# Transformer block with stick-breaking, dilated and differential attention, gates and MLP

A Trainium2 kernel in Tile, and a series of changes to it. Each change is traced through the code, then its result is given.

The kernel walks a list of `items`, each a group of TensorE matmuls into a PSUM bank (two for the first item) whose result is evacuated at the start of the next item. `fill` loads weights by DMA into `raw` buffers or, for `own` loads, `s` slots, and `split_next` splits each into a rounded high part on ScalarE and a remainder on VectorE, so that matmuls over pairs keep precision. Between items and half-way through them `step` advances generators for the attention heads (`sb_head`, `dil_head`, `da_block`), admitted by `gap` and by a budget of PSUM banks. Most intermediate tiles share the tag `s` with `NSLOT` = 42 slots, and attention banks share the tag `at` with 6. Tile orders the engines by the tiles they read and write, and gives the slots of a tag in the order in which the code first writes its tiles.

## The inputs

The reference program's inputs, by name, type and shape:

~~~text
x: float32 [1, 512, 1024]
p: float32 [1, 1, 512, 256]
w_in: float32 [1, 1024, 10752]
da_lambda: float32 [1, 4, 64]
da_norm: float32 [1, 128]
w_branch_da: float32 [1, 512, 1024]
w_branch_sb: float32 [1, 512, 1024]
w_branch_dil: float32 [1, 512, 1024]
w_out: float32 [1, 1024, 1024]
ln1_g: float32 [1, 1024]
ln1_b: float32 [1, 1024]
w_up: float32 [1, 1024, 4096]
w_down: float32 [1, 4096, 1024]
w_ple_gate: float32 [1, 1024, 1024]
w_ple: float32 [1, 256, 1024]
ln2_g: float32 [1, 1024]
ln2_b: float32 [1, 1024]
rel_bias: float32 [32, 16]
~~~

## The kernel

This version passes the check below. Parts that the changes do not touch are left out, as marked.

~~~python
import math
from collections import deque
from contextlib import ExitStack
import numpy as np
import concourse.bass as bass
from concourse import mybir
from concourse.masks import make_identity
F32 = mybir.dt.float32
F32R = mybir.dt.float32r
BF16 = mybir.dt.bfloat16
AF = mybir.ActivationFunctionType
OP = mybir.AluOpType
S = 512
D = 1024
P = 128
FF = 4096
ALPHA = 2.0 ** 0.25
EPS = 1e-5
LAM_INIT = 0.8 - 0.6 * math.exp(0.0)
NEG = -1.0e30
REL_BUCKETS = 32
REL_MAX_DIST = 2048
OFF = {}
_o = 0
for _n, _s in (("da_q", 512), ("da_k", 512), ("da_v", 512), ("sb_q", 512), ("sb_k", 512),
               ("sb_v", 512), ("dl_q", 1536), ("dl_k", 1536), ("dl_v", 1536), ("gate", 3072)):
    OFF[_n] = _o
    _o += _s
def main_order():
    o = [("T", "sb_q", 0), ("T", "sb_k", 0), ("T", "sb_q", 1), ("T", "sb_k", 1), ("V", "sb_v", 0)]
    for j in (2, 3):
        o += [("T", "sb_q", j), ("T", "sb_k", j)]
    for h in range(4):
        for g in range(3):
            o += [("T", "dl_q", 4 * g + h), ("T", "dl_k", 4 * g + h)]
            if h == 1:
                o += [("V", "dl_v", g)]
    for h in range(4):
        o += [("T", "da_q", h), ("T", "da_k", h)]
        if h == 1:
            o += [("V", "da_v", 0)]
    for j in range(8):
        for i in range(3):
            o += [("T", "gate", 8 * i + j)]
    return o
def trunk(tc, a, out):
    nc = tc.nc
    es = ExitStack()
    with es:
        big = es.enter_context(tc.tile_pool(name="big", bufs=64))
        ring = es.enter_context(tc.tile_pool(name="ring", bufs=1))
        one = es.enter_context(tc.tile_pool(name="one", bufs=1))
        psum = es.enter_context(tc.tile_pool(name="psum", bufs=1, space=bass.MemoryType.PSUM))
        dram = es.enter_context(tc.tile_pool(name="dram", bufs=1, space=bass.MemoryType.DRAM))
        nc.scalar.preload_act_table_set("natural_log_exp_and_others")
        NSLOT = 42
        uid = [0]
        def nm(s):
            uid[0] += 1
            return f"{s}_{uid[0]}"
        def slot(name, dt=F32):
            return big.tile([P, 512], dt, name=nm(name), tag="s", bufs=NSLOT)
        def small(name, n):
            return one.tile([P, n], F32, name=nm(name), tag=f"sm{n}", bufs=12 if n < 8 else 8)
        def mm_bank():
            return psum.tile([P, 512], F32, name=nm("mm"), tag="mm", bufs=2)
        def at_bank():
            return psum.tile([P, 512], F32, name=nm("at"), tag="at", bufs=6)
        def mm3(ps, wh, wl, xh, xl, start, stop):
            nc.tensor.matmul(ps, wh, xh, start=start, stop=False, skip_group_check=True)
            nc.tensor.matmul(ps, wh, xl, start=False, stop=False, skip_group_check=True)
            nc.tensor.matmul(ps, wl, xh, start=False, stop=stop, skip_group_check=True)
        flip = [0]
        def cp(o, i):
            flip[0] ^= 1
            if flip[0]:
                nc.scalar.copy(o, i)
            else:
                nc.vector.tensor_copy(o, i)
        def split_psum(ps, name, scale=1.0):
            h = slot(name + "h", F32R)
            lo = slot(name + "l", F32R)
            nc.scalar.activation(h, ps, AF.Copy, scale=scale)
            nc.vector.scalar_tensor_tensor(lo, ps, scale, h.bitcast(F32), op0=OP.mult, op1=OP.subtract)
            return h, lo
        def sub_hi(o, ps, sc, hi):
            nc.vector.scalar_tensor_tensor(o, ps, sc, hi.bitcast(F32), op0=OP.mult, op1=OP.subtract)
        A, B = slice(0, 64), slice(64, 128)
        def evac_stacked(ps, name, sc):
            ta, tb = slot(name + "a", F32R), slot(name + "b", F32R)
            nc.scalar.activation(ta[A], ps[A], AF.Copy, scale=sc)
            nc.scalar.activation(tb[B], ps[B], AF.Copy, scale=sc)
            sub_hi(ta[B], ps[A], sc, ta[A])
            sub_hi(tb[A], ps[B], sc, tb[B])
            return ta, tb
        def evac_twice(ps, name, sc):
# ... lines 97 to 101 left out
            sub_hi(lb[B], ps[B], sc, tb[B])
            nc.scalar.copy(ta[B], ta[A].bitcast(F32))
            nc.vector.tensor_copy(la[B], la[A].bitcast(F32))
            nc.scalar.copy(tb[A], tb[B].bitcast(F32))
            nc.vector.tensor_copy(lb[A], lb[B].bitcast(F32))
            return (ta, la), (tb, lb)
        def mm_pair(ps, st, tw, side, cs, cm, start, stop):
            hi, lo = tw[side]
            nc.tensor.matmul(ps, st[side][:, cs], hi[:, cm], start=start, stop=False, skip_group_check=True)
            nc.tensor.matmul(ps, st[side][:, cs], lo[:, cm], start=False, stop=stop, skip_group_check=True)
        RING, RAW, NSUM = 7, 4, 3
        ORDERED, AHEAD = 17, 4
        loads, sums, chunks, placed = [], [], [], []
        st = {"dma": 0, "sum": 0, "split": 0, "most": 4}
        def load(src, w, own=False):
            s = {"src": src, "w": w, "uses": 0, "own": own}
            loads.append(s)
            return s
        def total(s1, s2):
            s = {"of": (s1, s2), "w": s1["w"], "uses": 0}
            s1["uses"] += 1
            s2["uses"] += 1
            sums.append(s)
            return s
        def chunk_of(s):
            c = {"from": s, "w": s["w"]}
            s["uses"] += 1
            chunks.append(c)
            return c
        def chunk(src, w):
            return chunk_of(load(src, w))
        def fill():
            while st["dma"] < min(len(loads), st["most"]):
                s = loads[st["dma"]]
                if not s["own"]:
                    if len(placed) >= RAW and placed[-RAW]["uses"]:
                        break
                    placed.append(s)
                if s["own"]:
                    s["raw"] = slot("rawx")[:, :s["w"]]
                else:
                    r = ring.tile([P, 1024], F32, name=nm("raw"), tag="raw", bufs=RAW)
                    s["raw"] = r[:, :s["w"]]
                if 0 < st["dma"] < ORDERED:
                    with tc.issue_after(st["load"]):
                        i = nc.sync.dma_start(s["raw"], s["src"])
                else:
                    i = nc.sync.dma_start(s["raw"], s["src"])
                st["load"] = getattr(i, "ins", i)
                if st["dma"] == AHEAD:
                    tc.add_manual_dep(st["load"], st["cast"].name, mybir.DependencyInfo(
                        mybir.DependencyClass.Sync, mybir.DependencyReason.DATA), reason="first loads alone")
                st["dma"] += 1
                add()
            add()
        def add():
            while st["sum"] < len(sums) and (st["sum"] < NSUM or sums[st["sum"] - NSUM]["uses"] == 0):
                s = sums[st["sum"]]
                if any("raw" not in x for x in s["of"]):
                    break
                r = ring.tile([P, 1024], F32, name=nm("wsum"), tag="wsum", bufs=NSUM)
                s["raw"] = r[:, :s["w"]]
                nc.vector.tensor_add(s["raw"], s["of"][0]["raw"], s["of"][1]["raw"])
                for x in s["of"]:
                    x["uses"] -= 1
                st["sum"] += 1
        tie = []
        def issue_split():
            with ExitStack() as ties:
                for i in tie:
                    ties.enter_context(tc.issue_after(i))
                split_next()
        def split_next():
            c = chunks[st["split"]]
            w = c["w"]
            if c.get("dst") is None:
                h = ring.tile([P, 1024], F32R, name=nm("wh"), tag="wh", bufs=RING)
                lo = ring.tile([P, 1024], F32R, name=nm("wl"), tag="wl", bufs=RING)
                parts = [(h[:, :w], lo[:, :w], 0, w)]
                c["h"], c["l"] = parts[0][:2]
            else:
                parts = c["dst"]
            for h, lo, a0, a1 in parts:
                raw = c["from"]["raw"][:, a0:a1]
                cast = nc.scalar.copy(h, raw)
                if st["split"] == 0:
                    st["cast"], st["most"] = getattr(cast, "ins", cast), 1 << 30
                i = nc.vector.tensor_sub(lo, raw, h.bitcast(F32))
                st["low"] = getattr(i, "ins", i)
            c["from"]["uses"] -= 1
            st["split"] += 1
        def pump(limit, most=2):
            n = 0
            while n < most and st["split"] < len(chunks) and st["split"] < limit + RING:
                fill()
                issue_split()
                n += 1
            fill()
        items = []
        def item(cs, mm, ev, need=None, bank=None):
            items.append({"c": cs, "mm": mm, "ev": ev, "need": need, "bank": bank})
        xhT = one.tile([P, 8, 512], F32R, name="xhT", tag="XH", bufs=1)
        xlT = one.tile([P, 8, 512], F32R, name="xlT", tag="XL", bufs=1)
# ... lines 205 to 207 left out
        def x_chunk(k):
            c = chunk_of(load(xt[:, k, :], 512, True))
            c["dst"] = [(xh[k], xl[k], 0, 512)]
            c["h"] = None
        T = {}
        V = {}
        gate_raw = {}
        scale = {"da_q": 0.125, "sb_q": 0.125, "dl_q": 128.0 ** -0.5}
        def t_item(nt, name, j):
            w = a["wt"][nt - 2]
            cs = [chunk(w.rearrange("p k m -> p (k m)"), 1024)]
            def mm(ps):
                c = cs[0]
                for k in range(8):
                    s = slice(k * P, k * P + P)
                    mm3(ps, c["h"][:, s], c["l"][:, s], xh[k], xl[k], k == 0, k == 7)
                    if k == 3:
                        yield
            item(cs, mm, t_evac(name, j))
        def t_evac(name, j):
            def ev(ps):
                sc = scale.get(name, 1.0)
                if name in ("sb_k", "da_q"):
                    T[name, j] = evac_stacked(ps, name, sc)
                elif name in ("sb_q", "da_k"):
                    T[name, j] = evac_twice(ps, name, sc)
                elif name == "gate":
                    t = slot("graw")
                    cp(t, ps)
# ... lines 237 to 250 left out
        def first_item():
            w = a["w0"].rearrange("p k m -> p (k m)")
            cs = {}
            for k in range(8):
                x_chunk(k)
                if k in (0, 1, 3, 5, 7):
                    n = 256 if k in (0, 7) else 512
                    c = chunk_of(load(w[:, 256 * k:256 * k + n], n, True))
                    for i in range(n // 256):
                        cs[k + i] = (c, 256 * i)
            def mm(ps):
                for k in range(8):
                    c, o = cs[k]
                    for i, (m, x) in enumerate((("h", xh), ("l", xh), ("h", xl))):
                        for t in range(2):
                            nc.tensor.matmul(ps[t], c[m][:, o + t * P:o + t * P + P], x[k], start=k == 0 and i == 0,
                                             stop=k == 7 and i == 2, skip_group_check=True)
            def ev(ps):
                for t in range(2):
                    t_evac(*order[t][1:])(ps[t])
            item([cs[k][0] for k in (0, 1, 3, 5, 7)], mm, ev, bank=lambda: (at_bank(), at_bank()))
        def v_items(nv, name, g):
            cs = [chunk(a["wv"][nv, c].rearrange("p k n -> p (k n)"), 1024) for c in range(4)]
# ... lines 274 to 318 left out
        def gate_sig(i, j):
            t = gate_raw.pop(8 * i + j)
            with tc.issue_after(last_exp[0]):
                nc.scalar.activation(t, t, AF.Sigmoid)
            sg[i, j] = t
# ... lines 324 to 332 left out
                def mm(ps, i=i):
                    c = c2 if i == 2 else c1
                    for k in range(4):
                        s = slice(((i % 2) * 4 + k) * P, ((i % 2) * 4 + k) * P + P)
                        h, lo = oTs[4 * i + k]
                        mm3(ps, c["h"][:, s], c["l"][:, s], h, lo, k == 0, k == 3)
# ... lines 339 to 356 left out
        LEAD = 2
# ... lines 358 to 375 left out
        def ln_consts(g, b):
            for n in (g, b):
                t = [slot(n) for _ in range(2)]
                for h in range(2):
                    src = a[n]
                    nc.gpsimd.dma_start(t[h], bass.AP(tensor=src.tensor, offset=src.offset + 512 * h,
                                                      ap=[[0, P], [1, 512]]))
                lnc[n] = t
        def layer_norm(ts, g, b, fin):
            s6 = one.tile([P, 2, 6], F32, name=nm("bn6"), tag="bn6", bufs=3)
# ... lines 386 to 394 left out
            for h in range(2):
                nc.vector.scalar_tensor_tensor(ts[h], ts[h], r, lnc[b][h], op0=OP.mult, op1=OP.add)
                fin(h, ts[h])
        def layer_norm_act(ts, sm, g, b, fin):
            sq = small("lsq", 2)
            junk = slot("junk")
# ... lines 401 to 410 left out
            def rest():
                for h in range(2):
                    nc.vector.scalar_tensor_tensor(ts[h], ts[h], r, lnc[b][h], op0=OP.mult, op1=OP.add)
                    fin(h, ts[h])
            return rest
        xn = {}
        def load_xn(tt):
            for h in range(2):
                t = slot("xn")
                nc.gpsimd.dma_start(t, a["xn"][:, tt, 512 * h:512 * h + 512])
                xn[tt, h] = t
# ... lines 422 to 426 left out
                    def mm(ps, tt=tt, cs=cs):
                        for k in range(8):
                            c = cs[k // 2]
                            s = slice((k % 2) * 512, (k % 2) * 512 + 512)
                            h, lo = merged[k]
                            q = slice(tt * P, tt * P + P)
                            nc.tensor.matmul(ps, h[:, q], c["h"][:, s], start=k == 0, stop=False)
                            nc.tensor.matmul(ps, h[:, q], c["l"][:, s], start=False, stop=False)
                            nc.tensor.matmul(ps, lo[:, q], c["h"][:, s], start=False, stop=k == 7)
                    def ev(ps, tt=tt, half=half):
                        y = xn.pop((tt, half))
                        nc.vector.scalar_tensor_tensor(y, y, ALPHA, ps, op0=OP.mult, op1=OP.add)
                        x1[tt, half] = y
                        if half:
                            pending.append(ln1_gen(tt))
                    item(cs if tt == 3 else [], mm, ev, need=cs)
        def ln1_gen(tt):
            def fin(h, t):
                pass
# ... lines 446 to 448 left out
            if not x1T:
                bh = one.tile([P, 8, 512], F32R, name="x1hT", tag="XH", bufs=1)
                bl = one.tile([P, 8, 512], F32R, name="x1lT", tag="XL", bufs=1)
# ... lines 452 to 469 left out
                    def mm(ps, tt=tt, half=half):
                        c = cs[half]
                        for k in range(2):
                            s = slice(k * 512, k * 512 + 512)
                            q = slice(tt * P, tt * P + P)
                            h, lo = pTs[k]
                            nc.tensor.matmul(ps, h[:, q], c["h"][:, s], start=k == 0, stop=False)
                            nc.tensor.matmul(ps, h[:, q], c["l"][:, s], start=False, stop=False)
                            nc.tensor.matmul(ps, lo[:, q], c["h"][:, s], start=False, stop=k == 1)
                    def ev(ps, tt=tt, half=half):
                        t = slot("ple")
                        cp(t, ps)
                        ple[tt, half] = t
# ... lines 483 to 487 left out
                    def mm(ps, tt=tt, cs=cs):
                        for k in range(8):
                            c = cs[k // 2]
                            s = slice((k % 2) * 512, (k % 2) * 512 + 512)
                            q = slice(tt * P, tt * P + P)
                            nc.tensor.matmul(ps, x1T[k][:, q], c["h"][:, s], start=k == 0, stop=False)
                            nc.tensor.matmul(ps, x1T[k][:, q], c["l"][:, s], start=False, stop=False)
                            nc.tensor.matmul(ps, x1Tl[k][:, q], c["h"][:, s], start=False, stop=k == 7)
                    def ev(ps, tt=tt, half=half):
                        g = slot("sg2")
                        nc.scalar.activation(g, ps, AF.Sigmoid)
                        nc.vector.tensor_mul(g, g, ple.pop((tt, half)))
                        t = x1[tt, half]
                        nc.vector.scalar_tensor_tensor(t, t, ALPHA, g, op0=OP.mult, op1=OP.add)
                        acc[tt, half] = t
                        if half and tt > 1:
                            nc.vector.tensor_sub(acc[tt - 2, 1], acc[tt - 2, 1], t)
# ... lines 505 to 511 left out
        HB = slice(0, 256)
        HC = slice(256, 512)
        def mlp_items():
            nb = 7
            def up(f, free=True):
                c = chunk(a["wu"][f].rearrange("p k m -> p (k m)"), 1024)
                def mm(ps):
                    for k in range(8):
                        s = slice(k * P, k * P + P)
                        mm3(ps, c["h"][:, s], c["l"][:, s], x1T[k], x1Tl[k], k == 0, k == 7)
# ... lines 522 to 533 left out
                return c
            def split(t, cols=slice(0, 512)):
                h = slot("hh", F32R)
                lo = slot("hl", F32R)
                nc.scalar.copy(h[:, cols], t[:, cols])
                nc.vector.tensor_sub(lo[:, cols], t[:, cols], h[:, cols].bitcast(F32))
                return h, lo
# ... lines 541 to 565 left out
            def down(b, p, r, c, free=()):
                last = b == nb - 1
                stays = p in (1, 6, 7)
                def bank():
                    if b == 0:
                        keep[p, r] = at_bank()
                    return keep[p, r]
                def mm(ps):
                    q = slice(r * P, r * P + P)
                    for i in range(2):
                        h, lo = left[2 * b + i, p]
                        s = slice(i * 512, i * 512 + 512)
                        go = i == 0 and (b == 0 or not stays)
                        end = i == 1 and (last or not stays)
                        nc.tensor.matmul(ps, h[:, q], c["h"][:, s], start=go, stop=False, skip_group_check=True)
                        nc.tensor.matmul(ps, h[:, q], c["l"][:, s], start=False, stop=False, skip_group_check=True)
                        nc.tensor.matmul(ps, lo[:, q], c["h"][:, s], start=False, stop=end, skip_group_check=True)
# ... lines 583 to 604 left out
            def plain(cs, c2, c3, c4):
# ... lines 606 to 608 left out
                def part(tt, half, cc):
# ... lines 610 to 628 left out
                    def ev(ps):
# ... lines 630 to 636 left out
                                def fin(h, y):
                                    (nc.sync if h else nc.scalar).dma_start(
                                        out[0, tt * P:tt * P + P, 512 * h:512 * h + 512], y)
# ... lines 640 to 650 left out
                        if (half, cc) == ends[2]:
                            last_norm()
                    free = [cp] if p and r else []
                    if (tt, half, cc) == (3, *ends[2]):
                        free = list(cs.values())
                    item(free, mm, ev, need=list(cs.values()) + ([cp] if p else []),
                         bank=at_bank if tt == 3 else None)
                def last_norm():
                    ts = [acc[3, 0], acc[3, 1]]
# ... lines 660 to 679 left out
            for b in range(nb):
                wd = a["wd"][b]
                ld = lambda i: load(wd[i].rearrange("p k n -> p (k n)"), 1024)
                up(4 * b + 4)
                s11 = ld(0)
# ... lines 685 to 721 left out
            plain({(i // 2, i % 2): chunk(wd[i].rearrange("p k n -> p (k n)"), 1024) for i in range(4)}, c2, c3, c4)
        wout_at = len(items)
        ple_items()
        wout_items()
        pleg_items()
        mlp_items()
        zero = slot("zero", BF16)
        nc.vector.memset(zero, 0.0)
        warm = at_bank()
        for i in range(9):
            nc.tensor.matmul(warm, zero[:, 0:P], zero, start=i == 0, stop=i == 8, skip_group_check=True)
        pump(8, 13)
        ident = one.tile([P, P], F32, name="ident")
        make_identity(nc, ident)
        identb = one.tile([P, P], BF16, name="identb")
        mhalf = one.tile([P, 1], F32, name="mhalf")
        nc.vector.memset(mhalf, -0.5)
        ones_f = slot("ones_f")[:, :P]
        nc.gpsimd.memset(ones_f, -1.0)
        ones_r = one.tile([P, P], F32R, name="ones_r")
# ... lines 742 to 744 left out
        tri_r = one.tile([P, P], F32R, name="tri_r")
# ... lines 746 to 749 left out
        mask_b = one.tile([P, 2, P], BF16, name="mask_b")
        def sb_consts():
            nc.vector.tensor_copy(identb, ident)
            nc.vector.tensor_copy(mask_b, mask_f)
            nc.vector.tensor_copy(tri_r, tri_f)
            nc.vector.tensor_copy(ones_r, ones_f)
        pump(8, 1)
        with tc.issue_after(st["low"]):
            sb_consts()
        rel = one.tile([33, 16], F32, name="rel")
        nc.vector.memset(rel, NEG)
        rv = dram.tile([16, 640], F32, name="rv")
        def rel_vec(cols, segs):
            for src, d0, n in segs:
                ps = at_bank()
                nc.tensor.matmul(ps[0:4, :n], rel[:, cols], src, start=True, stop=True)
                sb = slot("rvs")[0:4, :]
                nc.scalar.copy(sb[:, :n], ps[0:4, :n])
                nc.gpsimd.dma_start(rv[cols, d0:d0 + n], sb[:, :n])
                yield
        def shifted(h0, n, m):
            ts = []
            per = 512 // m
            for i in range(0, n, per):
                t = slot("sh")
                s = rv[h0 + i:h0 + i + 1, 0:1]
                nc.gpsimd.dma_start(t.rearrange("p (h m) -> p h m", m=m),
                                    bass.AP(tensor=s.tensor, offset=s.offset,
                                            ap=[[1, P], [640, per], [1, m]]))
                ts.append(t)
            return ts, m
        def turned(ts, m):
            outs = []
            for t in ts:
                f = slot("shf")
                nc.vector.tensor_copy(f.rearrange("p (h m) -> p h m", m=m)[:, :, ::-1],
                                      t.rearrange("p (h m) -> p h m", m=m))
                outs += [f[:, m * e:m * e + m] for e in range(512 // m)]
            return outs
        tab_da = tab_g0 = tab_g1 = tab_g2 = None
        def tables():
            nonlocal tab_da, tab_g0, tab_g1, tab_g2
            oh = [slot("oh") for _ in range(3)]
            ohd = a["onehot"]
            nc.gpsimd.dma_start(oh[0][:33, :], ohd[:, 0:512])
            nc.gpsimd.dma_start(oh[1][:33, :], ohd[:, 512:1024])
            nc.gpsimd.dma_start(oh[2][:33, :], ohd[:, 1024:1536])
            yield from rel_vec(slice(0, 4), [(oh[0][:33, :], 0, 512), (oh[1][:33, 0:128], 512, 128)])
            yield from rel_vec(slice(4, 8), [(oh[1][:33, 128:512], 0, 384)])
            yield from rel_vec(slice(8, 12), [(oh[2][:33, 0:256], 0, 256)])
            yield from rel_vec(slice(12, 16), [(oh[2][:33, 256:512], 0, 256)])
            tab_g0 = shifted(4, 4, 256)
            tab_g1 = shifted(8, 4, 128)
            tab_g2 = shifted(12, 4, 128)
            tab_da = shifted(0, 4, 512)
        def turn_tables():
            nonlocal tab_da, tab_g0, tab_g1, tab_g2
            tab_g0, tab_g1, tab_g2, tab_da = [turned(*t) for t in (tab_g0, tab_g1, tab_g2, tab_da)]
        lam = one.tile([P, 1], F32, name="lam")
        gcol = one.tile([P, 1], F32, name="gcol")
        fold = one.tile([P, P], F32, name="fold")
        foldT = one.tile([P, P], F32, name="foldT")
        exf = one.tile([P, 8], F32, name="exf")
        pick = one.tile([P, 64], F32, name="pick")
        lams = []
        def load_consts():
            lamt = slot("lamt")[:, :256].rearrange("p (a b) -> p a b", a=4)
# ... lines 817 to 825 left out
        def make_lam():
            lamt = lams[0]
            lp = one.tile([P, 2], F32, name="lp")
            for i in range(2):
                nc.vector.scalar_tensor_tensor(lamt[:, 2 * i, :], lamt[:, 2 * i, :], 1.0, lamt[:, 2 * i + 1, :],
                                               op0=OP.mult, op1=OP.mult, accum_out=lp[:, i:i + 1])
            nc.scalar.activation(lp, lp, AF.Exp)
            nc.vector.tensor_sub(lam, lp[:, 0:1], lp[:, 1:2])
            nc.vector.tensor_scalar(lam, lam, LAM_INIT, -1.0, op0=OP.add, op1=OP.mult)
            nc.vector.tensor_scalar(gcol, gcol, 1.0 - LAM_INIT, None, op0=OP.mult)
        pTs = {}
        def load_pT():
            raw = one.tile([P, 8, 512], F32, name="pTraw", tag="XL", bufs=1)
            hl = one.tile([P, 8, 512], F32R, name="pThl", tag="XH", bufs=1)
            nc.gpsimd.dma_start(raw[:, 0:2, :], a["pT"])
            nc.scalar.copy(hl[:, 0:2, :], raw[:, 0:2, :])
            nc.vector.tensor_sub(hl[:, 2:4, :], raw[:, 0:2, :], hl[:, 0:2, :].bitcast(F32))
            for k in range(2):
                pTs[k] = (hl[:, k, :], hl[:, 2 + k, :])
        def split_sb(pr):
            h, lo = slot("oTh", F32R), slot("oTl", F32R)
            nc.vector.tensor_copy(h, oT[4 + pr])
            nc.vector.tensor_sub(lo, oT[4 + pr], h.bitcast(F32))
            oTs[4 + pr] = (h, lo)
        def sb_head(hd):
            pr, side = hd // 2, hd % 2
            rs = (A, B)[side]
            while ("sb_q", pr) not in T or ("sb_k", pr) not in T:
                yield
            blk = [(0, 0, 0, 512), (1, 1, 0, 384), (2, 2, 0, 256), (3, 2, 256, 256)]
            bank = [at_bank() for _ in range(3)]
            for kb, bi, c0, n in reversed(blk):
                ps = bank[bi][:, c0:c0 + n]
                mm_pair(ps, T["sb_k", pr], T["sb_q", pr], side, slice(kb * P, kb * P + P), slice(S - n, S),
                        kb != 2, False)
                if kb == 3:
                    nc.tensor.matmul(ps, identb, mask_b.rearrange("p a b -> p (a b)"), start=False, stop=False,
                                     skip_group_check=True)
                else:
                    nc.tensor.matmul(ps[:, 0:P], identb, mask_b[:, 1, :], start=False, stop=False,
                                     skip_group_check=True)
            w = [512, 384, 512]
            sph, spl = {}, {}
            for bi in (2, 1, 0):
                n = w[bi]
                ps = bank[bi][:, :n]
                e = slot("e")[:, :n]
                nc.scalar.activation(e, ps, AF.Abs)
                nc.scalar.activation(e, e, AF.Exp, scale=-1.0)
                ln = nc.scalar.activation(e, e, AF.Ln, bias=1.0)
                nc.vector.scalar_tensor_tensor(e, ps, 0.0, e, op0=OP.max, op1=OP.add)
                h = slot("sph", F32R)[:, :n]
                lo = slot("spl", F32R)[:, :n]
                nc.vector.tensor_copy(h, e)
                low = nc.vector.tensor_sub(lo, e, h.bitcast(F32))
                if hd == 0 and bi == 2:
                    tie[:] = [getattr(i, "ins", i) for i in (ln, low)]
                sph[bi], spl[bi] = h, lo
                yield
            ah, al = {}, {}
            for kb, bi, c0, n in reversed(blk):
                ps = bank[bi][:, c0:c0 + n]
                for hl in (sph, spl):
                    nc.tensor.matmul(ps, tri_r, hl[bi][:, c0:c0 + n], start=False, stop=False, skip_group_check=True)
                for kb2, bi2, d0, n2 in blk[kb + 1:]:
                    for hl in (sph, spl):
                        nc.tensor.matmul(bank[bi][:, c0 + n - n2:c0 + n], ones_r, hl[bi2][:, d0:d0 + n2],
                                         start=False, stop=False, skip_group_check=True)
                if kb == 3:
                    continue
                n = w[bi]
                e = slot("a")[:, :n]
                nc.scalar.activation(e, bank[bi][:, :n], AF.Exp)
                h = slot("ah", F32R)[:, :n]
                lo = slot("al", F32R)[:, :n]
                nc.vector.tensor_copy(h, e)
                nc.vector.tensor_sub(lo, e, h.bitcast(F32))
                ah[bi], al[bi] = h, lo
                if kb != 1:
                    yield
            while ("sb_v", 0, 3) not in V:
                yield
            po = at_bank()
            for kb, bi, c0, n in blk:
                v = V["sb_v", 0, kb][hd // 4][:, hd % 4]
                nc.tensor.matmul(po[:, S - n:S], v.rearrange("p two d -> p (two d)"), ah[bi][:, c0:c0 + n],
                                 start=kb == 0, stop=False, skip_group_check=True)
                nc.tensor.matmul(po[A, S - n:S], v[:, 0, :], al[bi][:, c0:c0 + n], start=False, stop=kb == 3,
                                 skip_group_check=True)
            done = 4 + pr in oT
            if not done:
                oT[4 + pr] = slot("oT")
            t = slot("ot")
            nc.scalar.copy(t[A], po[B, :])
            nc.vector.tensor_add(oT[4 + pr][rs, :], po[A, :], t[A])
            if done:
# ... lines 922 to 926 left out
        def da_block(hd, qb):
            while ("da_q", hd) not in T or ("da_k", hd) not in T:
                yield
            n = (qb + 1) * P
            nk = max(n, 256)
            lg, ssum, mx = [], small("ss", 2), small("mx", 2)
            for m in range(2):
# ... lines 934 to 936 left out
                t = slot("lg")[:, :n]
                nc.vector.tensor_tensor_reduce(out=t, in0=ps[:, :n], in1=tab_da[hd][:, 384 - 128 * qb:512],
                                               scale=1.0, scalar=-3.0e38, op0=OP.add, op1=OP.max,
                                               accum_out=mx[:, m:m + 1])
                lg.append(t)
            nc.vector.tensor_scalar(mx, mx, -1.0, None, op0=OP.mult)
            for m in range(2):
                e = nc.scalar.activation(lg[m], lg[m], AF.Exp, bias=mx[:, m:m + 1], accum_out=ssum[:, m:m + 1])
                last_exp[0] = getattr(e, "ins", e)
            r = small("rr", 2)
            nc.vector.reciprocal(r, ssum)
# ... lines 948 to 957 left out
            yield
            while ("da_v", 0, qb) not in V:
                yield
            yield
            if hd not in da_po:
                da_po[hd] = at_bank()
                da_left[hd] = 4
                da_ss[hd] = small("ms", 4)
            po = da_po[hd]
            qs = slice(qb * P, qb * P + P)
            for kb in range(qb + 1):
                nc.tensor.matmul(po[:, qs], wT[:, kb * P:kb * P + P], V["da_v", 0, kb][:, hd * P:hd * P + P],
                                 start=kb == 0, stop=kb == qb, skip_group_check=True)
            scr = one.tile([P, P], F32, name=nm("scr"), tag="scr", bufs=2)
            ss = da_ss[hd]
# ... lines 973 to 991 left out
        def dil_head(hd):
# ... lines 993 to 996 left out
            stt = one.tile([P, 2, 8], F32, name=nm("st"), tag="st", bufs=4)
# ... lines 998 to 1035 left out
            r0 = one.tile([P, 4, 2, 4], F32, name=nm("r0"), tag="r0", bufs=2)
            nc.vector.tensor_mul(r0, stt[:, :, 4:8].rearrange("p a b -> p b a").unsqueeze(3).to_broadcast([P, 4, 2, 4]),
                                 exf[:, None, None, 0:4].to_broadcast([P, 4, 2, 4]))
            r1 = one.tile([P, 4, 2, 4], F32, name=nm("r1"), tag="r1", bufs=2)
# ... lines 1040 to 1043 left out
            nc.tensor.matmul(px[:, 0:32], fold, r0.rearrange("p b a c -> p (b a c)"), start=True, stop=True,
                             skip_group_check=True)
            nc.tensor.matmul(px[:, 32:64], foldT, r1.rearrange("p b a c -> p (b a c)"), start=True, stop=True,
                             skip_group_check=True)
            sel = one.tile([P, 64], F32, name=nm("sel"), tag="sel", bufs=2)
            nc.vector.tensor_mul(sel, px[:, 0:64], pick)
            oth = one.tile([P, 2, 8], F32, name=nm("ot"), tag="ot", bufs=2)
            nc.vector.tensor_reduce(oth[:, :, 0:4], sel[:, 0:32].rearrange("p (b a c) -> p a c b", b=4, a=2),
                                    axis=mybir.AxisListType.X, op=OP.add)
            nc.vector.tensor_reduce(oth[:, :, 4:8], sel[:, 32:64].rearrange("p (c a b) -> p a b c", c=4, a=2),
                                    axis=mybir.AxisListType.X, op=OP.add)
            mxx = small("mxx", 8)
            nc.vector.tensor_max(mxx, stt[:, 0, :], oth[:, 0, :])
            ex = one.tile([P, 2, 8], F32, name=nm("ex"), tag="ex", bufs=2)
# ... lines 1058 to 1064 left out
            nc.vector.tensor_mul(mxx, mxx, ex[:, 0, :])
            for qb, (bi, c0, n) in enumerate(pos):
                nc.vector.tensor_scalar(L0[bi][:, c0:c0 + n], L0[bi][:, c0:c0 + n], mxx[:, 4 + qb:5 + qb], None,
                                        op0=OP.mult)
            for c in range(4):
# ... lines 1070 to 1072 left out
            src0 = {}
            for qb, (bi, c0, n) in enumerate(pos):
                for j in range(n // P):
                    src0[qb, qb + 1 - n // P + j] = L0[bi][:, c0 + j * P:c0 + j * P + P]
            t0 = []
            for half in range(2):
                tp = at_bank()
                lst = [(kb, qb) for kb in (2 * half, 2 * half + 1) for qb in (kb, kb + 1) if qb < 4]
                for i, (kb, qb) in enumerate(lst):
                    nc.tensor.transpose(tp[:, i * P:i * P + P], src0[qb, kb], ident)
                t = slot("pt0")
                cp(t[:, :len(lst) * P], tp[:, :len(lst) * P])
                t0.append(t)
            yield
# ... lines 1087 to 1095 left out
            yield
            while any(("dl_v", g, 3) not in V for g in range(3)):
                yield
            po = at_bank()
            hs = slice(hd * P, hd * P + P)
            for kb in range(4):
                n = 256 if kb < 3 else P
                nc.tensor.matmul(po[:, kb * P:kb * P + n], V["dl_v", 0, kb][:, hs],
                                 t0[kb // 2][:, (kb % 2) * 256:(kb % 2) * 256 + n], start=kb == 0, stop=False,
                                 skip_group_check=True)
            for g in range(2):
                for c in range(4):
                    nc.tensor.matmul(po[:, c::4], V["dl_v", 1 + g, c][:, hs], t12[g][:, c * P:c * P + P],
                                     start=False, stop=g == 1 and c == 3, skip_group_check=True)
            oTs[8 + hd] = split_psum(po, "oT")
            yield
        SB_PERIOD, DIL_PERIOD, DA_PERIOD = 2, 1, 1
        pending = []
        waiting = deque()
        for hd in range(8):
            waiting.append((3, sb_head(hd), SB_PERIOD))
        for hd in range(4):
            waiting.append((3, dil_head(hd), DIL_PERIOD))
        for hd in range(4):
            for qb in range(4):
                waiting.append((2, da_block(hd, qb), DA_PERIOD))
        active = []
        BANKS = 8
        HALF = True
        last = [-99]
        gap = [7]
        clock = [0]
        def step():
            clock[0] += 1
            if waiting and sum(e[0] for e in active) + waiting[0][0] <= BANKS and clock[0] - last[0] >= gap[0]:
                active.append(waiting.popleft() + (clock[0],))
                last[0] = clock[0]
                if len(waiting) <= 20:
                    gap[0] = 1
            for e in list(active):
                if (clock[0] - e[3]) % e[2]:
                    continue
                try:
                    next(e[1])
                except StopIteration:
                    active.remove(e)
            for g in list(pending):
                try:
                    next(g)
                except StopIteration:
                    pending.remove(g)
        freed = 8
        prev = None
        for n, it in enumerate(items):
            if n == first_branch[0]:
                while any(4 + k not in oTs for k in range(8)):
                    step()
            if n == first_da[0]:
                while active or waiting:
                    step()
            need = it["need"] or it["c"]
            while any("h" not in c for c in need):
                pump(freed, 1)
            if prev is not None:
                prev[0]["ev"](prev[1])
            pump(freed, 1 if 2 < n < 10 else 2)
            if n == 4:
                tie.clear()
                with tc.issue_after(st["load"]):
                    load_consts()
            if n == 10:
                with tc.issue_after(st["low"]):
                    make_lam()
            if n == 13:
                pending.append(tables())
            if n == 22:
                turn_tables()
            if n == wout_at - 9:
                load_pT()
            if n == wout_at - 1:
                ln_consts("ln1_g", "ln1_b")
                for tt in range(4):
                    load_xn(tt)
            if n == wout_at + 24:
                ln_consts("ln2_g", "ln2_b")
            if n > 1:
                step()
            ps = it["bank"]() if it["bank"] else mm_bank()
            for _ in it["mm"](ps) or ():
                if HALF:
                    step()
            freed += len(it["c"])
            pump(freed, 0 if n < 10 else 2)
            prev = (it, ps)
            if n + 1 < len(items) and n >= wout_at and pending:
                pass
        prev[0]["ev"](prev[1])
def _bucket(d):
    d = np.maximum(np.asarray(d, np.int64), 0)
    me = REL_BUCKETS // 2
    r = np.log(np.maximum(d, 1).astype(np.float32) / np.float32(me)) / np.float32(math.log(REL_MAX_DIST / me))
    large = me + (r * np.float32(REL_BUCKETS - me)).astype(np.int32)
    return np.where(d < me, d, np.minimum(large, REL_BUCKETS - 1))
def _constants():
    oh = np.zeros((33, 1536), np.float32)
    def fill(c0, n, dist, valid):
        b = np.where(valid, _bucket(dist), 32)
        oh[b, c0 + np.arange(n)] = 1.0
    d = np.arange(640) - 127
    fill(0, 640, d, d >= 0)
# ... lines 1206 to 1218 left out
def _layout(x, p, w_in, da_lambda, da_norm, w_branch_da, w_branch_sb, w_branch_dil, w_out, ln1_g, ln1_b,
# ... lines 1220 to 1224 left out
    for kind, name, j in order:
        if kind == "T":
            c0 = OFF[name] + 128 * j
            tiles.append(w_in[:, c0:c0 + 128].reshape(8, 128, 128).transpose(1, 0, 2))
        else:
            c0 = OFF[name] + 512 * j
            vs.append(w_in[:, c0:c0 + 512].reshape(4, 2, 128, 512).transpose(0, 2, 1, 3))
    def token_major(w):
        k = w.shape[0] // 256
        return c(w.reshape(k, 2, 128, 2, 512).transpose(3, 0, 2, 1, 4))
    def col_tiles(w):
        k, m = w.shape[0] // 128, w.shape[1] // 128
        return c(w.reshape(k, 128, m, 128).transpose(2, 1, 0, 3))
# ... lines 1238 to 1258 left out
def kernel(**inputs):
# ... lines 1260 to 1266 left out
    for name, v in laid.items():
        arrays[f"in_{name}_dram"] = v
        args[name] = nc.dram_tensor(f"in_{name}_dram", v.shape, _mybir.dt.from_np(v.dtype),
                                    kind="ExternalInput").ap()
    out = nc.dram_tensor("out_0_dram", (1, S, D), F32, kind="ExternalOutput").ap()
# ... lines 1272 to 1276 left out
~~~

## The check

Each version is built for the chip and then run in the instruction-level simulator with its race detector on. The run must end, and the outputs must be finite and agree with the reference within bounds. A version can fail by a data race (a PSUM bank conflict among them), a semaphore race, a deadlock, NaN or inf, wrong values, a read of memory that it has not written, or a refusal by the build. The simulator fills memory that was never written with NaN and refuses most reads of bytes that still belong to an earlier tile. Tile gives a tile its slot at its first write; tiles of one tag take their slots in the order in which the code first writes them, while other ready work may be reordered; a deadlock over slots is found when the kernel is built.

## Change 1, to the kernel above

~~~diff
--- before.py
+++ after.py
@@ -865,7 +865,7 @@
                     nc.tensor.matmul(ps[:, 0:P], identb, mask_b[:, 1, :], start=False, stop=False,
                                      skip_group_check=True)
             w = [512, 384, 512]
-            sph, spl = {}, {}
+            sph, spl, later = {}, {}, {}
             for bi in (2, 1, 0):
                 n = w[bi]
                 ps = bank[bi][:, :n]
@@ -881,16 +881,32 @@
                 if hd == 0 and bi == 2:
                     tie[:] = [getattr(i, "ins", i) for i in (ln, low)]
                 sph[bi], spl[bi] = h, lo
+                if bi == 2:
+                    later[2] = (256, (h[:, HC], lo[:, HC]))
+                    sm = slot("sm")[:, HB]
+                    nc.vector.tensor_add(sm, e[:, HB], e[:, HC])
+                    hl = slot("smp", F32R)
+                    nc.scalar.copy(hl[:, HB], sm)
+                    nc.vector.tensor_sub(hl[:, HC], sm, hl[:, HB].bitcast(F32))
+                    later[1] = (256, (hl[:, HB], hl[:, HC]))
+                elif bi == 1:
+                    nc.vector.tensor_add(e[:, 128:384], e[:, 128:384], sm)
+                    h = slot("smh", F32R)[:, :n]
+                    lo = slot("sml", F32R)[:, :n]
+                    nc.scalar.copy(h, e)
+                    nc.vector.tensor_sub(lo, e, h.bitcast(F32))
+                    later[0] = (384, (h, lo))
                 yield
             ah, al = {}, {}
             for kb, bi, c0, n in reversed(blk):
                 ps = bank[bi][:, c0:c0 + n]
                 for hl in (sph, spl):
                     nc.tensor.matmul(ps, tri_r, hl[bi][:, c0:c0 + n], start=False, stop=False, skip_group_check=True)
-                for kb2, bi2, d0, n2 in blk[kb + 1:]:
-                    for hl in (sph, spl):
-                        nc.tensor.matmul(bank[bi][:, c0 + n - n2:c0 + n], ones_r, hl[bi2][:, d0:d0 + n2],
-                                         start=False, stop=False, skip_group_check=True)
+                if kb < 3:
+                    n2, hl = later[kb]
+                    for t in hl:
+                        nc.tensor.matmul(bank[bi][:, c0 + n - n2:c0 + n], ones_r, t, start=False, stop=False,
+                                         skip_group_check=True)
                 if kb == 3:
                     continue
                 n = w[bi]
~~~

The change replaces the per-block `ones_r` matmuls in `sb_head` with matmuls over running sums of the softplus tiles, kept in `later`. Two things are to be checked: whether each pair in `later` holds the sum of exactly the later key blocks over the query columns it is added to, and whether the added `sm`, `smp`, `smh` and `sml` tiles find slots among `NSLOT` without a circular wait.

Bank 2 holds key block 2 in columns 0:256 and block 3 in 256:512, both for queries 256 to 511. `later[2]` is `h[:, HC]` and `lo[:, HC]`, block 3 alone. `sm` adds `e[:, HB]` and `e[:, HC]`, blocks 2 and 3, and `later[1]` puts it on bank 1's columns 128:384, the same queries. `e[:, 128:384]` gains `sm` after `sph[1]` and `spl[1]` have read `e`, and `later[0]` lands on bank 0's 128:512. Each pair sums exactly the later blocks.

In the kernel above `sph` and `spl` of banks 2 and 1 were read until `kb` 0, so a head kept two slots after its first softplus, four after its second, and seven while writing its third. Now bank 2's matmuls, which need no further slot, release `sph[2]` and `spl[2]`; `sm` and `smp` are the two kept. Bank 1's matmuls release `smp`, `sph[1]` and `spl[1]`, leaving `smh` and `sml`, and the third softplus peaks at five. No wait needs more slots than before, so the added tiles close no circle.

Verdict: it passes the check.

Result: the version passed the check.

## Change 2, on top of change 1

~~~diff
--- before.py
+++ after.py
@@ -28,10 +28,10 @@
     _o += _s
 def main_order():
     o = [("T", "sb_q", 0), ("T", "sb_k", 0), ("T", "sb_q", 1), ("T", "sb_k", 1), ("V", "sb_v", 0)]
-    for j in (2, 3):
-        o += [("T", "sb_q", j), ("T", "sb_k", j)]
     for h in range(4):
         for g in range(3):
+            if h == 1 and g < 2:
+                o += [("T", "sb_q", 2 + g), ("T", "sb_k", 2 + g)]
             o += [("T", "dl_q", 4 * g + h), ("T", "dl_k", 4 * g + h)]
             if h == 1:
                 o += [("V", "dl_v", g)]
@@ -886,14 +886,14 @@
                     sm = slot("sm")[:, HB]
                     nc.vector.tensor_add(sm, e[:, HB], e[:, HC])
                     hl = slot("smp", F32R)
-                    nc.scalar.copy(hl[:, HB], sm)
+                    nc.vector.tensor_copy(hl[:, HB], sm)
                     nc.vector.tensor_sub(hl[:, HC], sm, hl[:, HB].bitcast(F32))
                     later[1] = (256, (hl[:, HB], hl[:, HC]))
                 elif bi == 1:
                     nc.vector.tensor_add(e[:, 128:384], e[:, 128:384], sm)
                     h = slot("smh", F32R)[:, :n]
                     lo = slot("sml", F32R)[:, :n]
-                    nc.scalar.copy(h, e)
+                    nc.vector.tensor_copy(h, e)
                     nc.vector.tensor_sub(lo, e, h.bitcast(F32))
                     later[0] = (384, (h, lo))
                 yield
@@ -1143,7 +1143,8 @@
         clock = [0]
         def step():
             clock[0] += 1
-            if waiting and sum(e[0] for e in active) + waiting[0][0] <= BANKS and clock[0] - last[0] >= gap[0]:
+            if waiting and sum(e[0] for e in active) + waiting[0][0] <= BANKS and clock[0] - last[0] >= gap[0] \
+                    and not (len(waiting) == 20 and active):
                 active.append(waiting.popleft() + (clock[0],))
                 last[0] = clock[0]
                 if len(waiting) <= 20:
~~~

The change moves the last two `sb_q`/`sb_k` pairs among the `dl` tiles, puts two copies on VectorE, and holds the first `dil_head` until `active` is empty. Two things are to be checked: whether the `dl_q`, `dl_k` and `dl_v` tiles held meanwhile fit `NSLOT` alongside the `sb_head` tiles, and whether `items` and the weights from `_layout` follow the same new order.

`sb_k` 3 is now item 22, evacuated in item 23, where head 6 starts its softplus. At `SB_PERIOD` 2 and two steps an item, its `kb` 0 tiles come in item 27. At that `slot("al", F32R)` 42 slots are held: ten `dl_q` and `dl_k`, six `dl_v`, eight `shf`, six `oTh` and `oTl`, four `sb_v`, head 6's `a`, three `ah` and two `al`, and `sm` and `smp` of head 7, started seven steps after head 6.

`po`'s second matmul reads this `al`, so head 6 frees nothing. `sm` and `smp` wait for head 7's second `e`, a later `s` tile. The `dl` and `shf` tiles wait for heads written after head 7, because of `len(waiting) == 20 and active`; their `at` banks follow head 7's `po`, which needs head 7's later `ah`. `sb_v` waits for that `po`, and `oTh` and `oTl` for branch items, written only once `oTs` 4 to 11 exist. The circle is closed.

`_layout` loops `for kind, name, j in order`, so the weights follow the new order.

Verdict: it deadlocks.

Result: the version deadlocked.

~~~text
DeadlockException: Deadlock detected!
Tile pTraw_5281 (needed by I-5283, InstDMACopy from kernel.py::840) is waiting for a slot of tag 'XL' of pool 'one' (bufs=1); all of that tag's slots are held by xlT_71.
Tile mm_464_2096 (needed by I-2097, InstMatmult from kernel.py::70) is waiting for a slot of tag 'mm' of pool 'psum' (bufs=2); all of that tag's slots are held by mm_437_1982, mm_447_2036.
Tile wh_468_2133 (needed by I-2135, InstTensorCopy from kernel.py::186) is waiting for a slot of tag 'wh' of pool 'ring' (bufs=7); all of that tag's slots are held by wh_375_1701, wh_395_1787, wh_409_1850, wh_451_2070, wh_454_2076, wh_458_2084, wh_461_2090.
[cut]
~~~

## Change 3, to the kernel above

~~~diff
--- before.py
+++ after.py
@@ -28,10 +28,10 @@
     _o += _s
 def main_order():
     o = [("T", "sb_q", 0), ("T", "sb_k", 0), ("T", "sb_q", 1), ("T", "sb_k", 1), ("V", "sb_v", 0)]
-    for j in (2, 3):
-        o += [("T", "sb_q", j), ("T", "sb_k", j)]
     for h in range(4):
         for g in range(3):
+            if h == 1 and g < 2:
+                o += [("T", "sb_q", 2 + g), ("T", "sb_k", 2 + g)]
             o += [("T", "dl_q", 4 * g + h), ("T", "dl_k", 4 * g + h)]
             if h == 1:
                 o += [("V", "dl_v", g)]
@@ -1127,7 +1127,8 @@
         clock = [0]
         def step():
             clock[0] += 1
-            if waiting and sum(e[0] for e in active) + waiting[0][0] <= BANKS and clock[0] - last[0] >= gap[0]:
+            if waiting and sum(e[0] for e in active) + waiting[0][0] <= BANKS and clock[0] - last[0] >= gap[0] \
+                    and not (len(waiting) == 20 and active):
                 active.append(waiting.popleft() + (clock[0],))
                 last[0] = clock[0]
                 if len(waiting) <= 20:
~~~

The change moves the last two `sb_q`/`sb_k` pairs in `main_order` among the `dl` tiles and makes `step` hold the first `dil_head` until `active` is empty. Two things are to be checked: whether every `sb_head` can finish so that the hold lifts, and whether the `dl` tiles evacuated before then get slots without waiting on releases by a `dil_head` written later.

Heads 6 and 7 leave their first `while` once `T` has `sb_q` 3 and `sb_k` 3, now items 21 and 22, evacuated by item 23. Both are then written to their end, so the hold lifts, but all of `dil_head(0)` stands behind head 7 in the code.

At `SB_PERIOD` 2 and two steps an item, head 6 writes its `kb` 0 tiles in item 27. At that `slot("al", F32R)` these hold slots: ten `dl_q` and `dl_k`, six `dl_v`, eight `shf`, six `oTh` and `oTl`, four `sb_v`, head 6's `a`, three `ah` and two `al`, and `sph` and `spl` of head 7, started seven steps after head 6. That is all 42.

`po`'s second matmul reads this `al`, so head 6 frees nothing. Head 7's `sph` and `spl` wait for `ones_r` matmuls behind its next `e`, a later `s` tile. The `dl` tiles wait for `dil_head` banks, which follow head 7's `po` in the `at` order; that `po` needs head 7's `ah`, later again. The `shf` wait for heads behind head 7 too, `sb_v` for that `po`, and `oTh` and `oTl` for branch items, written only once `oTs` 4 to 11 exist. The wait is circular.

Verdict: it deadlocks.

Result: the version deadlocked.

~~~text
DeadlockException: Deadlock detected!
Tile pTraw_5249 (needed by I-5251, InstDMACopy from kernel.py::840) is waiting for a slot of tag 'XL' of pool 'one' (bufs=1); all of that tag's slots are held by xlT_71.
Tile al_406_1946 (needed by I-1948, InstTensorTensor from kernel.py::902) is waiting for a slot of tag 's' of pool 'big' (bufs=42); all of that tag's slots are held by a_404_1943, ah_391_1868, ah_402_1931, ah_405_1945, al_392_1869, al_403_1932, dl_k_138_719, dl_k_176_885, dl_k_201_1002, dl_k_276_1314, dl_k_384_1822, dl_q_130_674, dl_q_155_802, dl_q_187_933, dl_q_259_1231, dl_q_372_1764, dl_v_285_1366, dl_v_290_1402, dl_v_301_1465, dl_v_318_1539, dl_v_389_1858, dl_v_400_1921, oTh_164_835, oTh_283_1350, oTh_379_1800, oTl_165_836, oTl_284_1351, oTl_380_1801, sb_v_113_576, sb_v_119_616, sb_v_85_43 [cut]
[cut]
~~~
